# A change to a kernel

A Trainium2 kernel in raw Bass. Each change is traced through the code before it is run; then its result is given, and at the end why.

## The inputs

From the reference program:

~~~python
D_MODEL = 2048
BATCH = 1
SEQ = 256
DEPTH = 1
HEAD_DIM = 64
D_MIX = D_MODEL
N_MIX_HEADS = D_MIX // HEAD_DIM
N_CONV_GROUPS = N_MIX_HEADS // 4
N_FOX_HEADS = (N_MIX_HEADS - N_CONV_GROUPS) // 2
N_NSA_HEADS = N_MIX_HEADS - N_CONV_GROUPS - N_FOX_HEADS
NSA_GROUP = 4
N_NSA_KV = N_NSA_HEADS // NSA_GROUP
D_FOX = N_FOX_HEADS * HEAD_DIM
D_NSA = N_NSA_HEADS * HEAD_DIM
D_NSA_KV = N_NSA_KV * HEAD_DIM
D_CONV = N_CONV_GROUPS * HEAD_DIM
IN_SPLITS = (D_FOX, D_FOX, D_FOX, N_FOX_HEADS,
             D_NSA, D_NSA_KV, D_NSA_KV, D_NSA_KV, D_NSA_KV, D_NSA_KV, D_NSA_KV, 3 * N_NSA_HEADS,
             D_CONV, D_CONV)
D_IN = sum(IN_SPLITS)
D_FF = 4 * D_MODEL
Q_BLOCK = 128
CMP_LEN = 32
CMP_STRIDE = 16
SEL_LEN = 64
N_SEL = 16
WINDOW = 512
CONV_WIDTH = 31
N_BUCKETS = 32
MAX_DISTANCE = 128
EPS = 1e-6
NEG = -1e30
BIG = 1e9
kernel_name = "hybrid_fox_nsa_conformer_adaln_trunk"
_drawn_inputs = setup_inputs
def setup_inputs(seed: int = 0) -> dict:
    key = jax.random.key(seed)
    ks = jax.random.split(key, 24)
    n = jax.random.normal
    f32 = jnp.float32
    L, Dh = CMP_LEN, HEAD_DIM
    return {
        "x": n(ks[0], (BATCH, SEQ, D_MODEL), f32),
        "c": n(ks[1], (BATCH, D_MODEL), f32),
        "w_mod": n(ks[2], (DEPTH, D_MODEL, 6 * D_MODEL), f32) * (0.5 * D_MODEL ** -0.5),
        "b_mod": n(ks[3], (DEPTH, 6 * D_MODEL), f32) * 0.02,
        "norm1_g": 1.0 + 0.05 * n(ks[4], (DEPTH, D_MODEL), f32),
        "w_in": n(ks[5], (DEPTH, D_MODEL, D_IN), f32) * D_MODEL ** -0.5,
        "b_f": jax.random.uniform(ks[6], (DEPTH, N_FOX_HEADS), f32, 3.0, 6.0),
        "w_cmp_k": n(ks[7], (DEPTH, L, Dh, Dh), f32) * (L * Dh) ** -0.5,
        "w_cmp_v": n(ks[8], (DEPTH, L, Dh, Dh), f32) * (L * Dh) ** -0.5,
        "pos_cmp": n(ks[9], (DEPTH, L, Dh), f32) * 0.5,
        "conv_w": n(ks[10], (DEPTH, CONV_WIDTH, D_CONV), f32) * CONV_WIDTH ** -0.5,
        "conv_b": n(ks[11], (DEPTH, D_CONV), f32) * 0.02,
        "conv_ln_g": 1.0 + 0.05 * n(ks[12], (DEPTH, D_CONV), f32),
        "conv_ln_b": n(ks[13], (DEPTH, D_CONV), f32) * 0.02,
        "w_out": n(ks[14], (DEPTH, D_MIX, D_MODEL), f32) * D_MIX ** -0.5,
        "norm2_g": 1.0 + 0.05 * n(ks[15], (DEPTH, D_MODEL), f32),
        "w_mlp1": n(ks[16], (DEPTH, D_MODEL, D_FF), f32) * D_MODEL ** -0.5,
        "w_mlp2": n(ks[17], (DEPTH, D_FF, D_MODEL), f32) * D_FF ** -0.5,
        "rel_bias": n(ks[18], (N_BUCKETS, N_NSA_HEADS), f32) * 0.5,
        "final_g": 1.0 + 0.05 * n(ks[19], (D_MODEL,), f32),
    }
def setup_inputs(seed=0):
    import zlib
    import numpy as np
    out = dict(_drawn_inputs(seed))
    spreads = {}
    factors = {'norm1_g': 6.885,
     'b_f': 4.004,
     'conv_b': 29.718,
     'conv_ln_g': 24.863,
     'conv_ln_b': 62.929,
     'rel_bias': 2.702,
     'norm2_g': 4.973,
     'pos_cmp': 3.029}
    for name, (base, spread) in spreads.items():
        noise = np.random.default_rng([zlib.crc32(name.encode()), seed]).standard_normal(out[name].shape)
        drawn = base * np.exp(spread * noise) if base else spread * noise
        out[name] = __import__('jax').numpy.asarray(drawn.astype(out[name].dtype))
    for name, factor in factors.items():
        out[name] = (out[name] * factor).astype(out[name].dtype)
    return out
~~~

## The kernel

This version passes the check below. Parts that the changes do not touch are left out, as marked.

~~~python
import math
from contextlib import ExitStack
import numpy as np
import concourse.bass as bass
from concourse import mybir
P = 128
D = 2048
S = 256
TT = S // P
KT = D // P
FF = 4 * D
HD = 64
NFOX = 12
NNSA = 12
# ... lines 15 to 18 left out
CMP_LEN = 32
CONV_W = 31
CT = 4
D_CONV = CT * P
GW = 512
TAIL = 176
NB = 32
NEG = -1e30
SCALE = 8.0
EPS = 1e-6
QUARTERS = 4
HALVES = 8
N_IN = 11
# ... lines 32 to 35 left out
CA, CG, FV, FE, NQ, NS, NC, FA, FB, FC, TL = range(N_IN)
STRAIGHT = (FV, FE, TL)
OPEN_LONG = {FA: 3, FB: 0, FC: 1, TL: 2}
OPEN_LATE = {CA: 3, CG: 0, FV: 1, FE: 2}
UNITS = [(g, 0, 1, g % 4, True, g not in OPEN_LONG) for g in range(N_IN)]
# ... lines 41 to 44 left out
UNITS += [(g, 3, 1, i, True, True) for g, i in ((FA, 0), (FB, 1), (FC, 0))]
UNITS += [(g, 1, 3, i, True, True) for g, i in ((NQ, 1), (NS, 0), (NC, 1))]
UNITS += [(TL, 3, 1, 0, True, True)]
N_UNITS = len(UNITS)
COPIED = [u for u, (g, q, n, _, _, closed) in enumerate(UNITS) if closed and q + n < 4]
ADDED = [u for u, (g, q, n, _, _, closed) in enumerate(UNITS) if closed and q + n == 4]
BEFORE = [max((w for w in range(u) if UNITS[w][3] == UNITS[u][3]), default=None) for u in range(N_UNITS)]
IN_QUARTERS = [(g, q) for g, first, n, *_ in UNITS for q in range(first, first + n)]
N_IN_Q = len(IN_QUARTERS)
# ... lines 54 to 59 stand in the diff
G_OUT = N_IN
G_MLP = G_OUT + 4
N_GROUPS = G_MLP + 8 * QUARTERS
# ... lines 63 to 68 left out
TAP_HALF = FIRST_HALF[ADDED[1] + 1] + 6
FOX_AT = 72
FOX_STEPS = NFOX + 1
# ... lines 72 to 110 left out
def branch_of(a):
    return (a - NFOX) // 4 % 2
def head_of(a):
    return 4 * group_of(a) + a % 4
def pairs(step):
    first, count, t = (0, NFOX, step) if step < FOX_STEPS else (NFOX, 2 * NNSA, step - FOX_STEPS)
    if t % 2:
        return None, first + t - 1, None
    return first + t if t < count else None, None, first + t - 2 if t else None
MOD_FIRST = 8
# ... lines 121 to 127 stand in the diff
LATE_MODS = (4, 5, 6, 7, 9, 11, 12, 14, 15, 17, 18, 20)
assert MOD_FIRST + sum(MODS_AT.values()) == MOD_LATE
assert MOD_LATE + len(LATE_MODS) == MOD_G2
# ... lines 131 to 141 left out
def build(nc, x_d, c_d, crow_d, wmod_d, bcol_d, bmod_d, n1_d, n2_d, fg_d, main_d, tail_d, bf_d, wck_d, wcv_d, pos_d,
          convw_d, convb_d, lng_d, lnb_d, rel_d, onehot_d, out_d):
    f32, f32r = mybir.dt.float32, mybir.dt.float32r
    ALU, ACT, AX = mybir.AluOpType, mybir.ActivationFunctionType, mybir.AxisListType
    bias_scratch = nc.dram_tensor("bias_scratch", (NNSA, BPAD), f32, kind="Internal").ap()
    ctx = ExitStack()
    with ctx:
        def sb(name, shape, dt=f32, where=ctx):
            return where.enter_context(nc.sbuf_tensor(name, shape, dt))
        def sem(name):
            return ctx.enter_context(nc.semaphore(name))
        raw = [sb(f"raw{i}", [P, 4 * GW]) for i in range(4)]
        w_hi = [sb(f"w_hi{i}", [P, 2 * GW], f32r) for i in range(4)]
        w_lo = [sb(f"w_lo{i}", [P, 2 * GW], f32r) for i in range(4)]
        mod_raw = [sb(f"mod_raw{i}", [P, D]) for i in range(2)]
# ... lines 157 to 166 left out
        b_col = sb("b_col", [P, 4 * KT])
        seen = sb("seen", [P, 1])
        c_col = sb("c_col", [P, KT])
        c_tmp = sb("c_tmp", [P, KT])
        c_act = sb("c_act", [P, KT])
        n1 = sb("n1", [P, KT])
        n2 = sb("n2", [P, KT])
        scale_h = sb("scale_h", [P, KT])
        ssq = sb("ssq", [P, 3, TT, 4])
        mean_sq = sb("mean_sq", [P, TT])
        root = sb("root", [P, TT])
        rstd = sb("rstd", [P, TT])
        newton = sb("newton", [P, TT])
        bf_b = sb("bf_b", [P, NFOX])
        convw = sb("convw", [P, CT, CONV_W])
        convb = sb("convb", [P, CT])
        table = sb("table", [P, 3])
        lng = sb("lng", [P, CT])
        lnb = sb("lnb", [P, CT])
        pos_t = sb("pos_t", [P, CMP_LEN])
        rel_t = sb("rel_t", [NB, NNSA])
# ... lines 188 to 202 left out
        K = 1024
# ... lines 204 to 213 left out
        x_a = at("x_a", 0, [P, TT, D])
        sq_a = at("sq_a", 16 * K, [P, D])
        onehot = at("onehot", 24 * K, [NB, S])
# ... lines 217 to 248 left out
        y = at("y", 48 * K, [P, TT, D])
        y_out = [raw[i] for i in range(4)]
        p_cmp_t = z_t[:, 21:24, :]
        var_b, root_b, inv_b, newton_b = (conv_in[:, i, 0:S] for i in range(4))
        quad = [ctx.enter_context(nc.psum_tensor(f"quad{i}", [P, 4 * GW], f32)) for i in range(2)]
        pair = [quad[i // 2][:, i % 2 * 2 * GW:(i % 2 + 1) * 2 * GW] for i in range(4)]
# ... lines 255 to 262 stand in the diff
        hi_done = sem("hi_done")
        lo_done = sem("lo_done")
        pe_half = sem("pe_half")
# ... lines 266 to 269 left out
        mod_step = sem("mod_step")
# ... lines 271 to 274 left out
        act_sq = sem("act_sq")
        act_root = sem("act_root")
        dve_ms = sem("dve_ms")
        rstd_ok = sem("rstd_ok")
        xn_ok = sem("xn_ok")
        xn_act = sem("xn_act")
        late_ok = sem("late_ok")
        xt_ps = sem("xt_ps")
        xt_ok = sem("xt_ok")
        col_ok = sem("col_ok")
        h_ok = sem("h_ok")
# ... lines 286 to 341 left out
        y_ok = sem("y_ok")
        y_ok_act = sem("y_ok_act")
        y_out_s = sem("y_out_s")
# ... lines 345 to 350 stand in the diff
                return [(conv_in[:, :, CONV_W - 1:], by_feature)]
            if g == CG:
                return [(conv_y[:, :, :], by_feature)]
# ... lines 354 to 359 left out
            if g == TL:
# ... lines 361 to 366 left out
        def final_part(i):
            return i // 2, slice(i % 2 * (D // 2), (i % 2 + 1) * (D // 2))
        block = ctx.enter_context(nc.Block())
        @block.sync
        def _(sp):
# ... lines 372 to 408 stand in the diff
                        modulation(m, m % 2)
                        m += 1
                if turn == X2_TURN:
                    sp.wait_ge(mt_ps, 6)
                    for tt in range(TT):
                        sp.dma_start(x2[:, tt, :], x_d[tt * P:(tt + 1) * P, :]).then_inc(x2_in, 16)
# ... lines 415 to 429 left out
            sp.wait_ge(evac_dve, 4)
            sp.dma_start(acc[1][:, :], fg_d.to_broadcast([P, D])).then_inc(fg_in, 16)
            with sp.Fori(1, QUARTERS) as q:
                mlp_loads(q)
            for i in range(4):
                tt, half = i // 2, i % 2
                sp.wait_ge(y_ok_act if i % 2 else y_ok, i // 2 + 1)
                sp.dma_start(out_d[tt * P:(tt + 1) * P, half * D // 2:(half + 1) * D // 2],
                             y_out[i][:, 0:D // 2]).then_inc(y_out_s, 16)
            sp.wait_ge(y_out_s, 4 * 16)
        @block.gpsimd
        def _(pool):
# ... lines 442 to 466 left out
            for s in range(2):
                a = acc[1 - s]
                pool.wait_ge(mod_step, (1, MOD_G2 + 1)[s])
                nc.gpsimd.memset(a[:, :], 0.0).then_inc(acc_zero, 1)
                pool.wait_ge(acc_zero, s + 1)
                pool.dma_start(a[0:1, :], bmod_d[s:s + 1, :]).then_inc(acc_init[s], 16)
# ... lines 473 to 517 stand in the diff
                    A(h_f[b % 2][:, (k % 2) * S:(k % 2 + 1) * S], xn_t[:, k, :], ACT.Identity,
                      bias=m_sum[:, 2 * k:2 * k + 1], scale=scale_h[:, k:k + 1]).then_inc(h_ok, 1)
                act.wait_ge(h_ok, 2 * b + 2)
                A(act_hi[:, 2 * b:2 * b + 2, :], h_f[b % 2][:, :].rearrange("p (k t) -> p k t", k=2), ACT.Copy)\
                    .then_inc(h_hi, 1)
            def bias_rows():
                act.wait_ge(consts, 1)
                act.wait_ge(bias_ps, 1)
                A(bias_p[:, P - 1:P - 1 + S], aux[3][0:NNSA, 0:S], ACT.Copy, scale=SCALE).then_inc(bias_row, 1)
# ... lines 527 to 533 stand in the diff
            def conv_products(tap):
                if tap in SCALAR_TAPS:
                    i = SCALAR_TAPS.index(tap)
                    act.wait_ge(conv_sem, SCALAR_TAPS[i - 2] + 1 if i > 2 else 1)
                    for ct in range(CT):
                        dst = conv_y[:, ct, :] if tap == 0 else conv_p[i % 2][:, ct, :]
# ... lines 540 to 548 stand in the diff
                    last = A(score[a % 2][:, at:at + n], score[a % 2][:, at:at + n], ACT.Exp, scale=-1.0,
                             bias=neg_max[:, 2 * a + tt:2 * a + tt + 1],
                             accum_out=row_sum[:, 2 * a + tt:2 * a + tt + 1])
                last.then_inc(p_ready, 1)
            def copy_transposes(a):
# ... lines 554 to 556 left out
                A(prob_t[a % 2][:, :], head_bank[a % 2][:, 0:3 * P], ACT.Copy).then_inc(t_act, 1)
            def mix_hi(n):
                act.wait_ge(mt_ps, n + 1)
                dst = fox_hi[:, 2 * n:2 * n + 2, :] if n < 3 else nsa_hi[:, 2 * n - 6:2 * n - 4, :]
                A(dst, spare[:, :].rearrange("p (k t) -> p k t", k=2), ACT.Copy).then_inc(mt_hi, 1)
            def gate_piece(cg):
                act.wait_ge(pe_mod, cg + 1)
                A(acc[1][:, cg * GW:(cg + 1) * GW], spare[:, :], ACT.Copy).then_inc(gate_row, 1)
            def squares(n, cg, sums, junk):
                act.wait_ge(x2_sum, sums)
                for tt in range(TT):
                    A(junk[tt][:, cg * GW:(cg + 1) * GW], x2[:, tt, cg * GW:(cg + 1) * GW], ACT.Square,
# ... lines 569 to 580 stand in the diff
                if turn == TAP_HALF - 1:
                    act.wait_ge(evac_add, added(CG))
                    A(conv_y[:, :, :], conv_y[:, :, :], ACT.Sigmoid).then_inc(conv_sig, 1)
                if turn in H_AT:
                    scale_shift(H_AT[turn])
                if half is not None:
                    weight_hi_in(half)
                if step is not None:
                    scored, transposed, _ = pairs(step)
                    if scored is not None:
# ... lines 591 to 596 left out
                if turn in EARLY_TURNS:
                    i = 2 + EARLY_TURNS.index(turn)
                    act.wait_ge(pe_half, EARLY_END[i])
                    A(early[i - 2][:, :], pair[EARLY_PAIR[i]][:, :], ACT.Copy).then_inc(early_ok, 1)
                if turn == LF_TURN + 1:
                    act.wait_ge(evac_add, added(FE))
                    A(gate[:, :, :], val_n[:, :, COL_G:COL_G + 3 * NNSA], ACT.Sigmoid).then_inc(gate_ok, 1)
                    act.wait_ge(lf_in, 1)
                    A(lf[1][:, :, :], lf[1][:, :, :], ACT.Exp, scale=-1.0).then_inc(lf_exp, 1)
                if turn in MIX_TURNS:
                    mix_hi(MIX_TURNS.index(turn))
                if turn == NSA_TURN - PRE_ITEMS:
                    act.wait_ge(pe_half, IN_HALVES)
# ... lines 610 to 615 left out
                    A(k_swap[HD:P, :, :], z_t[0:HD, 18:21, :], ACT.Copy).then_inc(swap_ok, 1)
                    A(k_swap[0:HD, :, :], z_t[HD:P, 18:21, :], ACT.Copy).then_inc(swap_ok, 1)
                if turn == NSA_TURN:
                    act.wait_ge(ln_var, 1)
                    A(root_b, var_b, ACT.Sqrt).then_inc(ln_root, 1)
                if turn == NSA_TURN + 4:
                    act.wait_ge(ln_y, 1)
                    A(conv_in[:, :, 0:S], conv_y[:, :, :], ACT.Sigmoid).then_inc(ln_sig, 1)
                if turn == NSA_TURN + 6:
                    act.wait_ge(conv_fin, 1)
                    for b in range(2):
                        A(conv_hi[:, 2 * b:2 * b + 2, :], conv_y[:, 2 * b:2 * b + 2, :], ACT.Copy).then_inc(mc_hi, 1)
                if turn == NSA_TURN + 7:
                    act.wait_ge(cmp_x, 3)
                    A(p_cmp[:, :, :, 0:16], s_cmp[:, :, :, :], ACT.Exp, scale=1.0 / SCALE).then_inc(cmp_exp, 1)
# ... lines 631 to 639 left out
            act.wait_ge(dve_ms, 2)
            A(root[:, :], mean_sq[:, :], ACT.Sqrt).then_inc(act_root, 1)
            act.wait_ge(rstd_ok, 2)
            for n in range(2):
                cols = slice(n * (D // 2), (n + 1) * (D // 2))
                A(xn2[:, 1, cols], x2[:, 1, cols], ACT.Copy, scale=rstd[:, 1:2]).then_inc(xn_act, 1)
            act.wait_ge(col_ok, KT // 2 + 1)
            def scale_shift2(b, source):
                if b >= 2:
                    act.wait_ge(h2_ready, b - 1)
                for k in (2 * b, 2 * b + 1):
                    A(h2_f[b % 2][:, (k % 2) * S:(k % 2 + 1) * S], source[:, (k % 2) * S:(k % 2 + 1) * S],
                      ACT.Identity, bias=m_sum[:, 2 * KT + 2 * k:2 * KT + 2 * k + 1],
                      scale=scale_h[:, k:k + 1]).then_inc(h_ok, 1)
            def normalized(b):
# ... lines 655 to 657 left out
                else:
                    A(late_tile(b), aux[b % 2][:, :], ACT.Copy).then_inc(late_ok, 1)
            def first_relu(i):
                if i:
                    act.wait_ge(u_ready, i)
                A(relu[:, :], pair[UP_PAIR[i]][:, :], ACT.Relu).then_inc(up_used, 1)
            def copy_rest(q, i):
                act.wait_ge(u_ready, q * 4 + i)
                banks = quad[i % 2][:, :].rearrange("p (m h t) -> p m h t", m=4, h=2)
                A(relu[:, :].rearrange("p (k t) -> p k t", k=4), banks[:, :, 1, :], ACT.Copy).then_inc(up_copy, 1)
# ... lines 668 to 708 left out
            act.wait_ge(dve_ms, 3)
            A(root[:, :], mean_sq[:, :], ACT.Sqrt).then_inc(act_root, 1)
            act.wait_ge(rstd_ok, 3)
            act.wait_ge(y_gain, 4)
            for i in (1, 3):
                tt, cols = final_part(i)
                A(y_out[i][:, 0:D // 2], y[:, tt, cols], ACT.Copy, scale=rstd[:, tt:tt + 1]).then_inc(y_ok_act, 1)
        @block.tensor
        def _(pe):
            mm = nc.tensor.matmul
            def feature_rows(par, j, k, kk, begin, end):
                for m in range(4):
                    out = pair[par][:, m * S:(m + 1) * S]
                    cols = slice(kk * GW + m * P, kk * GW + (m + 1) * P)
# ... lines 723 to 727 left out
            def merged_rows(par, j, k, kk, begin, end):
                for m in range(4):
                    out = quad[par][:, m * GW:(m + 1) * GW]
                    cols = slice(kk * GW + m * P, kk * GW + (m + 1) * P)
# ... lines 732 to 736 left out
            def token_rows(par, j, k, kk, a_hi, a_lo, begin, end, width=GW):
                for tt in range(TT):
                    out = pair[par][:, tt * GW:tt * GW + width]
                    cols = slice(kk * width, (kk + 1) * width)
# ... lines 741 to 746 left out
            def up_group(g, par):
                for j in range(HALVES):
                    pe.wait_ge(lo_done, g * 8 + (j + 1))
# ... lines 750 to 752 left out
                    last.then_inc(pe_half, 1)
            def down_group(q, cg, gates=False):
                g = q * 8 + (G_MLP + 4 + cg)
                for j in range(HALVES):
                    if gates and j == 6:
                        pe.wait_ge(up_used, 4 * QUARTERS)
                        pe.wait_ge(mod_step, 6 * KT + 1)
                        rows(0, [aux[n][:, :] for n in range(4)])
                    pe.wait_ge(u_ready, q * 4 + (j // 2 + 1))
                    pe.wait_ge(lo_done, g * 8 + (j + 1))
# ... lines 763 to 765 left out
                    last.then_inc(pe_half, 1)
            def half_in(n):
# ... lines 768 to 775 left out
                pe.wait_ge(lo_done, n + 1)
                for kk in range(2):
# ... lines 778 to 780 left out
                    if g in STRAIGHT:
                        last = token_rows(at, n, k, kk, act_hi, act_lo, begin, end, TAIL if g == TL else GW)
                    else:
                        last = feature_rows(at, n, k, kk, begin, end)
                last.then_inc(pe_half, 1)
            def rows(a, banks):
                for cg in range(4):
# ... lines 788 to 795 stand in the diff
                    for tt in range(TT):
                        k = 2 * b + kk
# ... lines 798 to 803 stand in the diff
                if i >= 2 and j == 0:
                    pe.wait_ge(evac_add, added((NC, TL)[i - 2]))
                elif i < 2 and j == 0:
                    pe.wait_ge(early_ok, i + 1)
                elif i == 2 and j == 6:
                    pe.wait_ge(t_act, NFOX + 2 * NNSA)
                elif i == 3 and j == 6:
# ... lines 811 to 816 left out
                pe.wait_ge(lo_done, n + 1)
# ... lines 818 to 822 left out
                last.then_inc(pe_half, 1)
# ... lines 824 to 830 left out
            def scores(first):
# ... lines 832 to 835 left out
                else:
                    pe.wait_ge(t_act, first)
# ... lines 838 to 884 left out
            def mix_transposes(n):
                if n < 3:
                    pe.wait_ge(o_used, n + 1)
                    source = mix_f[:, :, 4 * n * HD:4 * (n + 1) * HD]
                else:
                    pe.wait_ge(mix_done, n - 2)
                    source = mix_n[:, :, 4 * (n - 3) * HD:4 * (n - 2) * HD]
# ... lines 892 to 912 left out
            def gate_rows(cg):
                pe.wait_ge(mod_step, MOD_H2 + 1)
                mm(spare[:, :], ones[:, :], acc[1][:, cg * GW:(cg + 1) * GW], start=True, stop=True)\
                    .then_inc(pe_mod, 1)
            for slot, (half, step) in enumerate(SLOTS):
                if step is not None:
                    scored, transposed, summed = pairs(step)
                    if summed is not None:
                        outputs(summed)
                        outputs(summed + 1)
                    if scored is not None:
                        scores(scored)
                    if transposed is not None:
# ... lines 926 to 936 stand in the diff
                if slot == MIX_SLOTS[0]:
                    pe.wait_ge(f_sb, 1)
                    mix_transposes(0)
                if slot == MIX_SLOTS[1]:
                    pe.wait_ge(mix_ready, 1)
                    mix_transposes(1)
                if slot == MIX_SLOTS[2]:
                    pe.wait_ge(mix_ready, 2)
                    mix_transposes(2)
                if slot == NSA_SLOT - 2:
# ... lines 947 to 1004 left out
                if slot == NSA_SLOT + 22:
                    pe.wait_ge(gate_row, 4)
                    compressed_outputs(2)
                if slot == MIX_SLOTS[5]:
                    pe.wait_ge(mix_mul, 6)
                    mix_transposes(5)
                if half is not None:
                    if half < IN_HALVES:
                        half_in(half)
                    else:
# ... lines 1015 to 1021 stand in the diff
                elif b >= KT // 4 + 2:
                    pe.wait_ge(late_ok, b - 1 - KT // 4)
                for kk in range(2):
# ... lines 1025 to 1029 left out
            def first_up():
                normalized(0)
                for n, (i, j) in enumerate(FIRST_UP):
# ... lines 1033 to 1039 left out
                    pe.wait_ge(lo_done, G_MLP * 8 + n + 1)
# ... lines 1041 to 1043 left out
                    last.then_inc(pe_half, 1)
# ... lines 1045 to 1066 left out
        def _(dve):
            v = nc.vector
            TS, TTn, STT = v.tensor_scalar, v.tensor_tensor, v.scalar_tensor_tensor
            chain = [0]
            def link(ins):
                ins.then_inc(dve_c, 1)
                chain[0] += 1
                dve.wait_ge(dve_c, chain[0])
            def weight_lo(g, j, width=GW):
                dve.wait_ge(hi_done, g * 8 + (j + 1))
                TTn(w_lo[j % 4][:, 0:2 * width], block_half(raw, j, width),
                    w_hi[j % 4][:, 0:2 * width].bitcast(f32), ALU.subtract).then_inc(lo_done, 1)
            def modulation_column(m, src, full, arrivals):
                dve.wait_ge(full, arrivals)
                col = m if m < MOD_G1 else m - KT
                v.tensor_tensor_reduce(out=src[:, :], in0=src[:, :], in1=acc[0][:, :], scale=1.0, scalar=0.0,
                                       op0=ALU.mult, op1=ALU.add, accum_out=m_col[:, col:col + 1])\
                    .then_inc(mod_step, 1)
            def modulation_row(m, k, gate, src, full, arrivals, first=False):
                dve.wait_ge(full, arrivals)
                if first:
                    dve.wait_ge(acc_init[gate], 16)
                dve.wait_ge(mod_step, m + 1)
                out = acc[1 - gate][:, :]
# ... lines 1091 to 1097 stand in the diff
                    modulation_column(m, *source)
            def scale_shift(first, count, done, gain, at):
                dve.wait_ge(mod_step, done + 1)
                cols = slice(2 * first, 2 * (first + count))
                link(TTn(m_sum[:, cols], m_col[:, cols], b_col[:, cols], ALU.add))
# ... lines 1103 to 1111 stand in the diff
                link(TTn(newton[:, :], newton[:, :], mean_sq[:, :], ALU.mult))
                link(TS(newton[:, :], newton[:, :], -0.5, 1.5, ALU.mult, ALU.add))
                TTn(rstd[:, :], rstd[:, :], newton[:, :], ALU.mult).then_inc(rstd_ok, 1)
            dve.wait_ge(c_sig, 1)
            TTn(c_act[:, :], c_tmp[:, :], c_col[:, :], ALU.mult)
            TTn(acc[0][:, :], acc[1][:, :], acc[0][:, :], ALU.mult).then_inc(mod_step, 1)
            dve.wait_ge(mod_step, 1)
            def split_h(b):
                dve.wait_ge(h_hi, b + 1)
                src = h_f[b % 2][:, :].rearrange("p (k t) -> p k t", k=2)
# ... lines 1122 to 1134 stand in the diff
                v.tensor_copy(act_hi[:, 2 * b:2 * b + 2, :], src).then_inc(h_hi, 1)
                dve.wait_ge(h_hi, KT // 2 + b + 1)
                TTn(act_lo[:, 2 * b:2 * b + 2, :], src, act_hi[:, 2 * b:2 * b + 2, :].bitcast(f32),
                    ALU.subtract).then_inc(h2_ready, 1)
            def add_tap(tap):
# ... lines 1140 to 1143 left out
                elif tap in VECTOR_TAPS:
                    dve.wait_ge(conv_sem, tap)
                    for ct in range(CT):
                        last = STT(conv_y[:, ct, :], conv_in[:, ct, tap:tap + S], convw[:, ct, tap:tap + 1],
                                   conv_y[:, ct, :], ALU.mult, ALU.add)
                    last.then_inc(conv_sem, 1)
                elif tap > 0:
                    n = SCALAR_TAPS.index(tap)
                    dve.wait_ge(conv_tap, n + 1)
# ... lines 1153 to 1159 stand in the diff
                last.then_inc(evac_add, 1)
            def bias_of(h, tt):
                n = (tt + 1) * P
# ... lines 1163 to 1178 left out
            def outputs(unit):
# ... lines 1180 to 1195 left out
                else:
# ... lines 1197 to 1199 left out
                    if group_of(a):
                        TTn(out, out, t, ALU.add).then_inc(mix_done, 1)
# ... lines 1202 to 1204 left out
            def compress_inputs(n):
                dve.wait_ge(evac_add, added(NC))
                dve.wait_ge(pe_half, IN_HALVES)
                dst, tokens, blocks = ((0, 0, 16), (1, 16, 15))[n]
                for odd in range(2):
                    src = z_t[odd * HD:(odd + 1) * HD, 21:24, :]
# ... lines 1211 to 1229 left out
            def mix_lo(n):
                dve.wait_ge(mt_hi, n + 1)
                hi, lo, k = (fox_hi, fox_lo, 2 * n) if n < 3 else (nsa_hi, nsa_lo, 2 * n - 6)
                TTn(lo[:, k:k + 2, :], spare[:, :].rearrange("p (k t) -> p k t", k=2),
                    hi[:, k:k + 2, :].bitcast(f32), ALU.subtract).then_inc(mix_ready, 1)
            upd3 = upd[:, :].rearrange("p (t n) -> p t n", t=TT)
            bank3 = [pair[i][:, :].rearrange("p (t n) -> p t n", t=TT) for i in range(4)]
            def out_residual(i):
                dve.wait_ge(pe_half, OUT_END[i])
# ... lines 1239 to 1241 left out
                cols = slice(i * GW, (i + 1) * GW)
                gated(bank3[OUT_PAIR[i]], acc[1], cols, i)
                dve.wait_ge(evac_dve, i + 1)
                TTn(x2[:, :, cols], x2[:, :, cols], upd3, ALU.add).then_inc(x2_sum, 1)
            def early3(i):
                return early[i - 2][:, :].rearrange("p (t n) -> p t n", t=TT)
            def early_gated(i):
                dve.wait_ge(early_ok, i - 1)
                dve.wait_ge(gate_row, 4)
                cols = slice(i * GW, (i + 1) * GW)
                link(TTn(early3(i), early3(i), view(acc[1][:, cols], [[0, TT], [1, GW]]), ALU.mult))
            def early_residual(i):
                cols = slice(i * GW, (i + 1) * GW)
                link(TTn(x2[:, :, cols], x2[:, :, cols], early3(i), ALU.add))
            def gated(bank3, row, cols, done):
                gate3 = view(row[:, cols], [[0, TT], [1, GW]])
                if done:
                    dve.wait_ge(x2_sum, done)
# ... lines 1260 to 1267 stand in the diff
                if step is not None:
                    scored, _, summed = pairs(step)
                    if scored is not None:
                        bias_scores(scored)
                        bias_scores(scored + 1)
# ... lines 1273 to 1279 stand in the diff
                if half is not None:
                    weight_lo_in(half)
                if 0 < turn - TAP_HALF - 1 < CONV_W:
                    add_tap(turn - TAP_HALF - 1)
                if turn - 1 in H_AT:
                    split_h(H_AT[turn - 1])
                if turn == LF_TURN:
                    dve.wait_ge(small_in, 16 * N_SMALL)
# ... lines 1288 to 1290 left out
                if turn == LF_TURN + 2:
# ... lines 1292 to 1302 left out
                    STT(log_f[:, :, :], s, -2.0, lf[0][:, :, :], ALU.mult, ALU.add).then_inc(lf_ok, 1)
# ... lines 1304 to 1324 left out
                if turn == NSA_TURN:
                    dve.wait_ge(ln_ps, 2)
                    TS(var_b, spare[:, S:2 * S], EPS, None, ALU.add).then_inc(ln_var, 1)
# ... lines 1328 to 1415 left out
            dve.wait_ge(rstd_ok, 2)
            for n in range(2):
                cols = slice(n * (D // 2), (n + 1) * (D // 2))
                TS(xn2[:, 0, cols], x2[:, 0, cols], rstd[:, 0:1], None, ALU.mult).then_inc(xn_ok, 1)
            def first_square(i):
# ... lines 1421 to 1427 left out
                TTn(u_lo[:, tiles, :], r3, u_hi[:, tiles, :].bitcast(f32), ALU.subtract).then_inc(u_ready, 1)
            def up_sum(q, i):
# ... lines 1430 to 1432 left out
                TTn(r3, r3, banks[:, :, 0, :], ALU.add).then_inc(up_used, 1)
                dve.wait_ge(up_used, q * 4 + (i + 1))
                STT(relu[:, :], relu[:, :], 0.0, relu[:, :], ALU.max, ALU.mult).then_inc(up_square, 1)
            def up_rest(q, i):
                tiles = slice(4 * i, 4 * i + 4)
                dve.wait_ge(u_cast, q * 4 + (i - 3))
                TTn(u_lo[:, tiles, :], relu[:, :].rearrange("p (k t) -> p k t", k=4),
                    u_hi[:, tiles, :].bitcast(f32), ALU.subtract).then_inc(u_ready, 1)
            def down_sum(q, cg, first=False):
                cols = slice(cg * GW, (cg + 1) * GW)
                dve.wait_ge(pe_half, q * 64 + 8 * (G_MLP + 4 + cg + 1))
                if first:
                    v.tensor_copy(y[:, :, cols], bank3[cg]).then_inc(evac_dve, 1)
                else:
                    dve.wait_ge(evac_dve, q * 4 + (cg + 1))
                    TTn(y[:, :, cols], y[:, :, cols], bank3[cg], ALU.add).then_inc(evac_dve, 1)
            def gate_y():
                dve.wait_ge(gate_row, 8)
                dve.wait_ge(evac_dve, 4 + 4 * (QUARTERS - 1))
                for cg in range(4):
                    cols = slice(cg * GW, (cg + 1) * GW)
                    link(TTn(y[:, :, cols], y[:, :, cols], view(acc[0][:, cols], [[0, TT], [1, GW]]), ALU.mult))
                    TTn(x2[:, :, cols], x2[:, :, cols], y[:, :, cols], ALU.add).then_inc(x2_sum, 1)
                    yield
            def down_last(cg):
                cols = slice(cg * GW, (cg + 1) * GW)
                done = 4 * QUARTERS + cg + 1
                dve.wait_ge(pe_half, 8 * (N_GROUPS - 4 + cg + 1))
                gated(bank3[cg], acc[0], cols, 8 + cg)
                dve.wait_ge(evac_dve, done)
                TTn(x2[:, :, cols], x2[:, :, cols], upd3, ALU.add).then_inc(x2_sum, 1)
# ... lines 1464 to 1466 left out
            def mlp_quarter(q, final=False):
                gating = gate_y()
                for i in range(8):
                    for j in range(HALVES):
# ... lines 1471 to 1474 left out
                        if j == 4 and i == 0:
                            down_sum(q - 1, 3, isinstance(q, int) and q == 1)
# ... lines 1477 to 1481 left out
                            next(gating)
                        weight_lo(q * 8 + (G_MLP + i), j)
                        if i < 4 and j == 3:
# ... lines 1485 to 1491 stand in the diff
                if n == 5:
                    split_h2(3)
                if n - 1 in LATE_H:
# ... lines 1495 to 1498 left out
                if n % 8 == 4 and n // 8 >= 5:
                    down_sum(0, n // 8 - 5, first=True)
# ... lines 1501 to 1516 left out
            dve.wait_ge(rstd_ok, 3)
            dve.wait_ge(y_gain, 4)
            for i in (0, 2):
                tt, cols = final_part(i)
                TS(y_out[i][:, 0:D // 2], y[:, tt, cols], rstd[:, tt:tt + 1], None, ALU.mult).then_inc(y_ok, 1)
# ... lines 1522 to 1602 left out
~~~

## The check

Each version is built for the chip and then run in the instruction-level simulator with its race detector on. The run must end, and the outputs must be finite and agree with the reference within bounds. A version can fail by a data race, a semaphore race, a deadlock, NaN or inf, wrong values, a read of memory that it has not written, or a refusal by the build. The simulator fills memory that was never written with NaN and refuses most reads of bytes that still belong to an earlier tile.

## Change 1, to the kernel above

~~~diff
--- before.py
+++ after.py
@@ -54,6 +54,10 @@
 FIRST_HALF = [2 * sum(unit[2] for unit in UNITS[:u]) for u in range(N_UNITS + 1)]
 HALF_AT = [(u, j) for u, unit in enumerate(UNITS) for j in range(2 * unit[2])]
 IN_HALVES = 2 * N_IN_Q
+HALF_AT[0:8] = [(n % 4, n // 4) for n in range(8)]
+UNIT_END = [5 + u if u < 4 else FIRST_HALF[u + 1] for u in range(N_UNITS)]
+FIRST_MODS = 4
+RAW_LOADS = (1, 1, 2, 2)
 assert N_IN_Q == 4 * N_IN
 def added(g):
     return 1 + [UNITS[u][0] for u in ADDED].index(g)
@@ -121,7 +125,7 @@
 MOD_G1 = 2 * KT
 MOD_H2 = 3 * KT
 MOD_G2 = 5 * KT
-MODS_AT = {2 * q + 1: 1 + (q in (3, 8)) for q in range(30) if q != 14}
+MODS_AT = {4: 1, 6: 1} | {2 * q + 1: 1 + (q in (3, 8)) for q in range(2, 30) if q != 14}
 MODS_AT |= {FOX_AT + AHEAD + t: 1 for t in range(1, 13)}
 MODS_AT |= {NSA_TURN + t: 1 for t in (0, 1, 2, 3, 4, 5, 6, 7, 9, 11, 12, 14, 16, 18, 20, 22, 24)}
 MOD_LATE = 68
@@ -255,8 +259,10 @@
         aux = [pair[2 + i // 2][:, i % 2 * GW:(i % 2 + 1) * GW] for i in range(4)]
         head_bank, o_bank, spare = aux[0:2], aux[2], aux[3]
         c_in = sem("c_in")
+        col_in = sem("col_in")
+        part_in = [sem(f"part_in{i}") for i in range(4)]
         small_in = sem("small_in")
-        x_in = sem("x_in")
+        x_in = [sem(f"x_in{i}") for i in range(TT)]
         consts = sem("consts")
         raw_full = [sem(f"raw_full{i}") for i in range(4)]
         mod_full = [sem(f"mod_full{i}") for i in range(2)]
@@ -345,6 +351,8 @@
         N_SMALL = 10
         def block_half(tensor, j, width):
             return tensor[(j // 2) % 4][:, (j % 2) * 2 * width:(j % 2 + 1) * 2 * width]
+        def first_half(n):
+            return raw[n % 4][:, n // 4 * 2 * GW:(n // 4 + 1) * 2 * GW]
         def results_of(g, bank):
             by_feature = bank[:, :].rearrange("p (k t) -> p k t", k=4)
             if g == CA:
@@ -372,37 +380,57 @@
             def weights(g, q):
                 sp.wait_ge(lo_done, (g - 1) * 8 + 2 * q + 2)
                 sp.dma_start(raw[q][:, :], main_d[g * 4 + q, :, :]).then_inc(raw_full[q], 16)
-            def weights_in(n):
-                sp.wait_ge(mod_step, MOD_FIRST - 4 + n + 2)
-                sp.dma_start(raw[n][:, :], main_d[n, :, :]).then_inc(raw_full[n], 16)
+            def first_part(n):
+                if n in (2, 3):
+                    sp.wait_ge(mod_step, n + 2)
+                sp.dma_start(first_half(n), main_d[n % 4, :, n // 4 * 2 * GW:(n // 4 + 1) * 2 * GW])\
+                    .then_inc(part_in[n] if n < 4 else raw_full[n - 4], 16)
             def modulation(m, slot):
-                if not (isinstance(m, int) and m < MOD_FIRST + 2):
-                    sp.wait_ge(mod_step, m)
+                sp.wait_ge(mod_step, m - 2 if isinstance(m, int) and m < 6 else m)
                 sp.dma_start(mod_raw[slot][:, :], wmod_d[m, :, :]).then_inc(mod_full[slot], 16)
+            sp.dma_start(c_col[:, :], c_d).then_inc(c_in, 16)
             sp.dma_start(acc[0][:, :], crow_d.to_broadcast([P, D])).then_inc(c_in, 16)
-            sp.dma_start(c_col[:, :], c_d).then_inc(c_in, 16)
-            sp.dma_start(n1[:, :], n1_d).then_inc(c_in, 16)
-            sp.dma_start(b_col[:, :], bcol_d).then_inc(c_in, 16)
+            for m in range(2):
+                sp.dma_start(mod_raw[m][:, :], wmod_d[m, :, :]).then_inc(mod_full[m], 16)
             for tt in range(TT):
-                sp.dma_start(x_a[:, tt, :], x_d[tt * P:(tt + 1) * P, :]).then_inc(x_in, 16)
-            for m in range(MOD_FIRST):
-                if m >= 4:
-                    sp.wait_ge(mod_step, m - 4 + 2)
-                sp.dma_start(raw[m % 4][:, :], wmod_d[m, :, :]).then_inc(raw_full[m % 4], 16)
+                sp.dma_start(x_a[:, tt, :], x_d[tt * P:(tt + 1) * P, :]).then_inc(x_in[tt], 16)
+            sp.dma_start(n1[:, :], n1_d).then_inc(col_in, 16)
+            sp.dma_start(b_col[:, :], bcol_d).then_inc(col_in, 16)
+            for m in range(2, 4):
+                sp.dma_start(raw[m][:, :], wmod_d[m, :, :]).then_inc(raw_full[m], 16)
+            first_part(0)
+            first_part(1)
+            loads = [(n2[:, :], n2_d),
+                     (rel_t[:, :], rel_d), (onehot[:, :], onehot_d),
+                     (bf_b[:, :], bf_d.to_broadcast([P, NFOX])), (convw[:, :, :], convw_d),
+                     (convb[:, :], convb_d), (lng[:, :], lng_d), (lnb[:, :], lnb_d),
+                     (pos_t[0:HD, :], pos_d), (pos_t[HD:P, :], pos_d)]
+            assert len(loads) == N_SMALL
+            for dst, src in loads:
+                sp.dma_start(dst, src).then_inc(small_in, 16)
+            modulation(4, 0)
+            first_part(2)
+            modulation(5, 1)
+            first_part(3)
+            modulation(6, 0)
+            first_part(4)
+            modulation(7, 1)
+            for n in range(5, 8):
+                first_part(n)
+            for n in range(2):
+                modulation(MOD_FIRST + n, n)
             def next_quarter(r):
-                sp.wait_ge(lo_done, 2 * (r - 4) + 2)
+                sp.wait_ge(lo_done, r + 1 if r < 8 else 2 * (r - 4) + 2)
                 g, q = IN_QUARTERS[r] if r < N_IN_Q else (None, None)
                 if g == TL:
                     sp.dma_start(raw[r % 4][:, 0:4 * TAIL], tail_d[q, :, :]).then_inc(raw_full[r % 4], 16)
                 else:
                     sp.dma_start(raw[r % 4][:, :], main_d[r, :, :]).then_inc(raw_full[r % 4], 16)
-            for n in range(4):
-                weights_in(n)
-                if n < 2:
-                    modulation(MOD_FIRST + n, n)
             m = MOD_FIRST + 2
             for turn, (half, _) in enumerate(TURNS):
-                if half is not None and half % 2:
+                if half is not None and 4 <= half < 8:
+                    next_quarter(half)
+                elif half is not None and half >= 8 and half % 2:
                     next_quarter(half // 2 + 4)
                 for _ in range(MODS_AT.get(turn, 0)):
                     if m < MOD_G2:
@@ -473,45 +501,45 @@
         @block.scalar
         def _(act):
             A = nc.scalar.activation
-            act.wait_ge(c_in, 4 * 16)
+            act.wait_ge(c_in, 2 * 16)
             A(c_tmp[:, :], c_col[:, :], ACT.Sigmoid)
             A(acc[1][:, :], acc[0][:, :], ACT.Sigmoid).then_inc(c_sig, 1)
-            loads = [(n2[:, :], n2_d),
-                     (rel_t[:, :], rel_d), (onehot[:, :], onehot_d),
-                     (bf_b[:, :], bf_d.to_broadcast([P, NFOX])), (convw[:, :, :], convw_d),
-                     (convb[:, :], convb_d), (lng[:, :], lng_d), (lnb[:, :], lnb_d),
-                     (pos_t[0:HD, :], pos_d), (pos_t[HD:P, :], pos_d)]
-            for dst, src in loads:
-                act.dma_start(dst, src).then_inc(small_in, 16)
-            assert len(loads) == N_SMALL
             def sqrt_table(n):
                 act.wait_ge(c_sig, 1)
                 A(table[:, n:n + 1], c_tmp[:, 0:1], ACT.Sqrt)
             sqrt_table(0)
-            act.wait_ge(x_in, 16 * TT)
-            for n in range(4 * TT):
-                tt, cg = n % TT, n // TT
-                A(sq_a[:, n * GW // 2:(n + 1) * GW // 2].bitcast(mybir.dt.bfloat16),
-                  x_a[:, tt, cg * GW:(cg + 1) * GW], ACT.Square, accum_out=ssq[:, 0, tt, cg:cg + 1])\
-                    .then_inc(act_sq, 1)
+            for tt in range(TT):
+                act.wait_ge(x_in[tt], 16)
+                A(sq_a[:, tt * (D // 2):(tt + 1) * (D // 2)].bitcast(mybir.dt.bfloat16), x_a[:, tt, :], ACT.Square,
+                  accum_out=ssq[:, 0, tt, 0:1]).then_inc(act_sq, 1)
             act.wait_ge(dve_ms, 1)
             A(root[:, :], mean_sq[:, :], ACT.Sqrt).then_inc(act_root, 1)
-            act.wait_ge(rstd_ok, 1)
-            for tt in range(TT):
-                A(x_a[:, tt, :], x_a[:, tt, :], ACT.Copy, scale=rstd[:, tt:tt + 1]).then_inc(xn_ok, 1)
-            for b in range(KT // 2):
+            def scale_x(half):
+                act.wait_ge(rstd_ok, 1)
+                cols = slice(half * (D // 2), (half + 1) * (D // 2))
+                for tt in range(TT):
+                    A(x_a[:, tt, cols], x_a[:, tt, cols], ACT.Copy, scale=rstd[:, tt:tt + 1]).then_inc(xn_ok, 1)
+            def copy_x(b):
                 act.wait_ge(xt_ps, b + 1)
                 A(xn_t[:, 2 * b:2 * b + 2, :], aux[b % 2][:, :].rearrange("p (k t) -> p k t", k=2),
                   ACT.Copy).then_inc(xt_ok, 1)
+            def first_hi(n):
+                act.wait_ge(part_in[n], 16)
+                A(w_hi[n][:, :], first_half(n), ACT.Copy).then_inc(hi_done, 1)
             def weight_hi(g, j, width=GW):
-                act.wait_ge(raw_full[j // 2], (g + (1 + MOD_FIRST // 4)) * 16)
-                if not (isinstance(g, int) and g == 0 and j < 4):
-                    act.wait_ge(pe_half, g * 8 + j - 3)
+                act.wait_ge(raw_full[j // 2], (g + RAW_LOADS[j // 2]) * 16)
+                act.wait_ge(pe_half, g * 8 + j - 3)
                 A(w_hi[j % 4][:, 0:2 * width], block_half(raw, j, width), ACT.Copy).then_inc(hi_done, 1)
             def weight_hi_in(n):
-                weight_hi(n // 8, n % 8, TAIL if n < IN_HALVES and UNITS[HALF_AT[n][0]][0] == TL else GW)
+                if n < 8:
+                    act.wait_ge(raw_full[n % 4], 16 * RAW_LOADS[n % 4])
+                    act.wait_ge(pe_half, n - 3)
+                    A(w_hi[n % 4][:, :], first_half(n), ACT.Copy).then_inc(hi_done, 1)
+                else:
+                    weight_hi(n // 8, n % 8, TAIL if n < IN_HALVES and UNITS[HALF_AT[n][0]][0] == TL else GW)
             def scale_shift(b):
                 act.wait_ge(col_ok, b + 1)
+                act.wait_ge(xt_ok, b + 1)
                 if b >= 2:
                     act.wait_ge(h_ready, b - 1)
                 for k in (2 * b, 2 * b + 1):
@@ -527,7 +555,7 @@
                 act.wait_ge(bias_row, 1)
                 act.dma_start(bias_scratch[:, :], bias_p[:, :]).then_inc(bias_out, 16)
             def copy_result(u):
-                act.wait_ge(pe_half, FIRST_HALF[u + 1])
+                act.wait_ge(pe_half, UNIT_END[u])
                 for dst, src in results_of(UNITS[u][0], pair[UNITS[u][3]]):
                     last = A(dst, src, ACT.Copy)
                 last.then_inc(evac_act, 1)
@@ -540,9 +568,21 @@
                         last = A(dst, conv_in[:, ct, tap:tap + S], ACT.Copy if tap else ACT.Identity,
                                  scale=convw[:, ct, tap:tap + 1], bias=0.0 if tap else convb[:, ct:ct + 1])
                     last.then_inc(conv_tap, 1)
-            for b in range(2):
-                scale_shift(b)
-                weight_hi_in(b)
+            scale_x(0)
+            copy_x(0)
+            copy_x(1)
+            first_hi(0)
+            scale_shift(0)
+            first_hi(1)
+            copy_x(2)
+            copy_x(3)
+            first_hi(2)
+            scale_x(1)
+            first_hi(3)
+            for b in range(4, 8):
+                copy_x(b)
+            bias_rows()
+            scale_shift(1)
             def exp_scores(a):
                 act.wait_ge(s_biased, a + 1)
                 for tt, (at, n) in enumerate(((0, P), (P, S))):
@@ -569,12 +609,10 @@
                       accum_out=ssq[:, n, tt, cg:cg + 1]).then_inc(act_sq, 1)
             junk = [xn2[:, tt, :] for tt in range(TT)]
             for turn, (half, step) in enumerate(TURNS):
-                if turn < 2:
+                if turn < FIRST_MODS:
                     continue
-                if turn == 5:
-                    bias_rows()
                 for u in COPIED:
-                    if turn == FIRST_HALF[u + 1] + 3:
+                    if turn == UNIT_END[u] + 3:
                         if u == COPIED[0]:
                             act.wait_ge(bias_out, 16)
                         copy_result(u)
@@ -788,8 +826,8 @@
                     last = mm(banks[cg], ones[:, :], acc[a][:, cg * GW:(cg + 1) * GW], start=True, stop=True)
                 last.then_inc(pe_mod, 1)
             pe.wait_ge(consts, 1)
-            pe.wait_ge(xn_ok, TT)
-            for b in range(KT // 2):
+            def x_transposes(b):
+                pe.wait_ge(xn_ok, 2 if b < 4 else 4)
                 if b >= 2:
                     pe.wait_ge(xt_ok, b - 1)
                 for kk in range(2):
@@ -798,6 +836,8 @@
                         last = nc.tensor.transpose(aux[b % 2][:, kk * S + tt * P:kk * S + (tt + 1) * P],
                                                    x_a[:, tt, k * P:(k + 1) * P], ident[:, :])
                 last.then_inc(xt_ps, 1)
+            for b in range(4):
+                x_transposes(b)
             def half_out(n):
                 i, j = OUT_ITEMS[n - IN_HALVES]
                 at = EARLY_PAIR[i] if i >= 2 and j < 3 else OUT_PAIR[i]
@@ -926,11 +966,12 @@
                         transposes(transposed)
                         transposes(transposed + 1)
                 if slot == 2:
+                    for b in range(4, 8):
+                        x_transposes(b)
                     pe.wait_ge(small_in, 16 * N_SMALL)
                     mm(spare[0:NNSA, 0:S], rel_t[:, :], onehot[:, :], start=True, stop=True).then_inc(bias_ps, 1)
-                if slot == FIRST_HALF[2]:
                     pe.wait_ge(xt_ok, KT // 2)
-                if slot == FIRST_HALF[3]:
+                if slot == 3:
                     pe.wait_ge(bias_row, 1)
                 if slot == F_SLOT:
                     forget_sums()
@@ -1015,7 +1056,7 @@
                         half_out(half)
             def normalized(b):
                 half = 1 if b < KT // 4 else 2
-                pe.wait_ge(xn_ok, TT + half)
+                pe.wait_ge(xn_ok, 2 * TT + half)
                 pe.wait_ge(xn_act, half)
                 if 2 <= b < KT // 4 + 2:
                     pe.wait_ge(h_ok, 2 * (KT // 2 + b - 1))
@@ -1091,7 +1132,7 @@
                 STT(out, src[:, :], c_act[:, bass.ds(k, 1)], out, ALU.mult, ALU.add).then_inc(mod_step, 1)
             def later_modulation(m):
                 n = m - MOD_FIRST
-                source = (mod_raw[n % 2], mod_full[n % 2], 16 * (n // 2 + 1))
+                source = (mod_raw[n % 2], mod_full[n % 2], 16 * (n // 2 + 4))
                 if MOD_G1 <= m < MOD_H2:
                     modulation_row(m, m - MOD_G1, 0, *source, first=m == MOD_G1)
                 else:
@@ -1103,9 +1144,11 @@
                 STT(scale_h[:, at:at + count], view(m_sum[:, cols], [[2, count]], 1), 1.0, gain[:, at:at + count],
                     ALU.add, ALU.mult).then_inc(col_ok, 1)
             def inverse_rms(n):
-                dve.wait_ge(act_sq, 4 * TT * (n + 1))
-                link(v.tensor_reduce(newton[:, :], ssq[:, n, :, :], AX.X, ALU.add))
-                TS(mean_sq[:, :], newton[:, :], 1.0 / D, EPS, ALU.mult, ALU.add).then_inc(dve_ms, 1)
+                dve.wait_ge(act_sq, TT + 4 * TT * n)
+                total = ssq[:, 0, :, 0] if n == 0 else newton[:, :]
+                if n:
+                    link(v.tensor_reduce(newton[:, :], ssq[:, n, :, :], AX.X, ALU.add))
+                TS(mean_sq[:, :], total, 1.0 / D, EPS, ALU.mult, ALU.add).then_inc(dve_ms, 1)
                 dve.wait_ge(act_root, n + 1)
                 link(v.reciprocal(rstd[:, :], root[:, :]))
                 link(TTn(newton[:, :], rstd[:, :], rstd[:, :], ALU.mult))
@@ -1122,13 +1165,30 @@
                 TTn(act_lo[:, 2 * b:2 * b + 2, :], src, act_hi[:, 2 * b:2 * b + 2, :].bitcast(f32),
                     ALU.subtract).then_inc(h_ready, 1)
             def weight_lo_in(n):
-                weight_lo(n // 8, n % 8, TAIL if n < IN_HALVES and UNITS[HALF_AT[n][0]][0] == TL else GW)
-            for m in range(MOD_FIRST):
-                if m == 2:
-                    inverse_rms(0)
-                modulation_column(m, raw[m % 4], raw_full[m % 4], 16 * (m // 4 + 1))
-                if m % 4 == 3:
-                    scale_shift(m // 2 - 1, 2, m + 1, n1, m // 2 - 1)
+                if n < 8:
+                    dve.wait_ge(hi_done, n + 1)
+                    TTn(w_lo[n % 4][:, :], first_half(n), w_hi[n % 4][:, :].bitcast(f32), ALU.subtract)\
+                        .then_inc(lo_done, 1)
+                else:
+                    weight_lo(n // 8, n % 8, TAIL if n < IN_HALVES and UNITS[HALF_AT[n][0]][0] == TL else GW)
+            modulation_column(0, mod_raw[0], mod_full[0], 16)
+            modulation_column(1, mod_raw[1], mod_full[1], 16)
+            inverse_rms(0)
+            modulation_column(2, raw[2], raw_full[2], 16)
+            modulation_column(3, raw[3], raw_full[3], 16)
+            dve.wait_ge(col_in, 2 * 16)
+            scale_shift(0, 2, 4, n1, 0)
+            weight_lo_in(0)
+            split_h(0)
+            weight_lo_in(1)
+            modulation_column(4, mod_raw[0], mod_full[0], 32)
+            weight_lo_in(2)
+            modulation_column(5, mod_raw[1], mod_full[1], 32)
+            weight_lo_in(3)
+            modulation_column(6, mod_raw[0], mod_full[0], 48)
+            modulation_column(7, mod_raw[1], mod_full[1], 48)
+            scale_shift(2, 2, 8, n1, 2)
+            split_h(1)
             def split_h2(b):
                 dve.wait_ge(h_ok, KT + 2 * b + 2)
                 src = h2_f[b % 2][:, :].rearrange("p (k t) -> p k t", k=2)
@@ -1153,7 +1213,7 @@
                     dve.wait_ge(conv_sem, tap)
                     TTn(conv_y[:, :, :], conv_y[:, :, :], conv_p[n % 2][:, :, :], ALU.add).then_inc(conv_sem, 1)
             def add_result(u):
-                dve.wait_ge(pe_half, FIRST_HALF[u + 1])
+                dve.wait_ge(pe_half, UNIT_END[u])
                 dve.wait_ge(evac_act, 1 + [UNITS[c][0] for c in COPIED].index(UNITS[u][0]))
                 for dst, src in results_of(UNITS[u][0], pair[UNITS[u][3]]):
                     last = TTn(dst, dst, src, ALU.add)
@@ -1260,8 +1320,8 @@
                 TTn(upd3, bank3, gate3, ALU.mult).then_inc(evac_dve, 1)
             m = MOD_FIRST
             for turn, (half, step) in enumerate(TURNS):
-                if turn < 2:
-                    split_h(turn)
+                if turn < FIRST_MODS:
+                    continue
                 if turn == 8:
                     dve.wait_ge(bias_out, 16)
                     link(v.memset(conv_in[:, :, 0:CONV_W - 1], 0.0))
@@ -1273,7 +1333,7 @@
                     if summed is not None and summed % 4 == 2:
                         outputs(summed // 4)
                 for u in ADDED:
-                    if turn == FIRST_HALF[u + 1] + 3:
+                    if turn == UNIT_END[u] + 3:
                         add_result(u)
                 if turn == TAP_HALF:
                     add_tap(-1)
@@ -1485,7 +1545,7 @@
                             gate2_row(q, i)
             def gate2_row(q, i, first=False):
                 modulation_row(q * 4 + (5 * KT + i), q * 4 + i, 1, mod_raw[i % 2], mod_full[i % 2],
-                               q * 32 + 16 * ((5 * KT - MOD_FIRST + i) // 2 + 1), first)
+                               q * 32 + 16 * ((5 * KT - MOD_FIRST + i) // 2 + 4), first)
             for b in range(3):
                 split_h2(b)
             for n in range(4, 8 * HALVES):
~~~

### Trace

1. Hunks in order.
- Tables: `HALF_AT[0:8]` becomes `(n % 4, n // 4)`, plus `UNIT_END`, `FIRST_MODS`, `RAW_LOADS`. `MODS_AT` moves two columns from turns 1 and 3 to 4 and 6.
- Semaphores: `col_in`, `part_in[4]`, `x_in[2]`. New view `first_half(n)`.
- SP: new load order, small loads taken over from ACT, new `next_quarter` wait.
- ACT: one square per `tt`, `scale_x` in halves, `first_hi`, `copy_x` interleaved, `bias_rows` earlier, turns 0 to 3 skipped.
- PE: `x_transposes` 0..3 before the slots and 4..7 at slot 2, waits at slots 2 and 3, `xn_ok` base 4.
- DVE: `mod_full` offset 4, `inverse_rms` counts, new straight prologue, `UNIT_END`.

2. Halves and weights. Half n belongs to unit n%4, j=n//4. `first_half(n)` is columns n//4*1024 onward of raw[n%4], loaded from `main_d[n % 4]`, which is quarter 0 of that unit. Half 5 is unit 1, j=1, k=2,3, second half of raw[1]. Unit u<4 finishes with half 4+u, so pe_half=5+u, equal to `UNIT_END`. For u=4, FIRST_HALF[5]=10, as before. The indices agree.

3. Are the modulation counts right? The acc multiply gives mod_step 1 and column m raises it to m+2. mod_raw[0] holds m=0, 4, 6, 8, so mod_full[0] reads 16, 32, 48, 64. DVE waits 16, 32, 48, then 16*(0//2+4)=64. Slot 1 holds 1, 5, 7, 9 likewise. Reuse: m=4 waits 2 (column 0 done), m=5 waits 3, m=6 waits 6 (column 4), m=7 waits 7, m=8 waits 8 (column 6). Each overwrite follows its reader, and two loads of one semaphore are never in flight together.

4. Raw slots. raw[2] and raw[3] take columns 2 and 3 first. `first_part(2)` waits mod_step 4, which is column 2 done; n=3 waits 5. raw_full[2] counts 16 for the column and 32 for `first_part(6)`; raw_full[0] counts 16 for `first_part(4)`. `RAW_LOADS` = (1,1,2,2) fits the waits for n=4..7. Then `next_quarter(4)` waits lo_done 5, so halves 0 and 4, both in raw[0], are split; r=7 waits 8. For r=8 the wait is 10, halves 8 and 9. At n=8, g=1: raw_full[0] must be 32, reached by `next_quarter(4)`; raw_full[2] at j=4 must be 48, its third load. MLP groups add one load each, so the formula continues.

5. Can w_hi or w_lo be overwritten while PE reads? Halves 0..3 fill the four slots for the first time. Half 4 waits `pe_half, n - 3` = 1. DVE writes w_lo[0] only after hi_done 5, which stands behind that wait. Closed by that line.

6. Normalization. Two squares raise act_sq to 2; `inverse_rms(0)` waits TT=2. Each later round adds 8: n=1 waits 10, n=2 waits 18. `sq_a[:, tt*1024:...]` seen as bf16 has 2048 elements, the width of x_a. Only `ssq[:, 0, :, 0]` is read for n=0, and both entries are written. `newton` is not read before the squaring link writes it. `scale_x(0)` gives xn_ok 2 for columns 0..1023; transposes b=0..3 use k up to 7, ending at column 1023. b≥4 waits 4. The later wait becomes 4+half, matching four increments.

7. PSUM. aux[0] and aux[1] are pair[2]; spare is the upper half of pair[3]. At slots 0 and 1 PE writes pair[0] and pair[1]. Taking slots 0..3 as halves 0..3, the late transposes come before half 2, which writes pair[2]; `pe.wait_ge(xt_ok, KT // 2)` lets ACT finish its reads first. Half 3 writes pair[3] after `bias_row` 1, which ACT raises after reading aux[3]. Between transposes, b=4 waits xt_ok 3, the copy of b=2. No bank is shared unguarded here.

8. Is there a cycle? ACT: scale_x(0) waits rstd_ok, needing DVE columns 0 and 1 from free loads. copy_x(0), copy_x(1) need xn_ok and consts, by way of PE. first_hi(0) has part_in[0]. scale_shift(0) needs col_ok 1, after columns 0..3 and col_in. DVE then does weight_lo 0, split_h(0), weight_lo 1; ACT reaches first_hi(1) without waiting for split_h. SP meets m=6 waiting mod_step 6, raised by column 4, whose load was issued earlier. copy_x(4) needs PE slot 2, after halves 0 and 1, which need lo_done 2 and block 0. bias_rows needs bias_ps, issued at slot 2 after the transposes. scale_shift(1) needs col_ok 2 from columns 4..7; DVE reaches those without needing block 1. split_h(1) waits h_hi 2, then turn 4 begins. PE half 4 is the first half that needs block 1. Does half 1 ask for h_ready 2? Its wait is in the lines left out of `half_in`; by its k it needs block 0 only. On the printed lines no cycle forms.

9. Evacuation. Copies of units 0..3 now fall at turns 8..11, unit 4 at 13, still in COPIED order. Half 8 writes pair[0] again; copy_result(0) comes at turn 8 before that turn's weight copy and needs pe_half 5 and bias_out, both attainable. The reuse wait itself is among the lines left out. DVE's conv_in memset at turn 8 still waits bias_out, which is behind the last x_a transposes.

10. Moved loads. n1 and b_col are read by DVE after `dve.wait_ge(col_in, 2 * 16)`. c_col and acc[0] are covered by c_in 32 and c_sig. rel_t and onehot stand behind small_in 160 on PE. xn_t is now read with the added `act.wait_ge(xt_ok, b + 1)`. MODS_AT keeps its sum, 4 and 6 replacing 1 and 3, so the asserts hold; DVE starts at turn 4 with m=8, where the first one is due.

11. Longer lives. x_a columns 1024 onward and onehot are read after h_f and act_hi are first written. Where h_f lies is in lines left out; the printed layout gives x_a 0..16K, sq_a to 24K, onehot at 24K, with no printed overlap. That stays open without a finding.

12. Forecast. No fault follows from the printed lines. The riskiest access is half 2 into pair[2] straight after the late transposes, closed by `pe.wait_ge(xt_ok, KT // 2)`; next is the reload of raw[2], closed by `sp.wait_ge(mod_step, n + 2)`. What remains is the unprinted `half_in` waits on block readiness and on bank reuse, and the unprinted aliases. A pass is expected.

Verdict before the run: it passes the check (chance of passing: 80 in 100).

### Result

The version passed the check.

## Why change 1 passed

A near version failed with a data race:

~~~text
RaceCondition: Single-core race (core 0)
READ(xn_t_62) without proper synchronization with prior op WRITE(xn_t_62) which is Activation instruction #9, but this READ is only synchronized with Activation instructions through #8.
Prior Instruction I-949 : ACT Activation wait:S[xt_ps]>=1 out=[dt.float32@xn_t_62_set:[[4096, 128], [1, 512]]] in=[dt.float32@quad1_set:[[2048, 128], [1, 512]], 0, 1, 0] func=ActivationFunctionType.Copy  update:S[xt_ok]++1
[cut]
~~~

From that version to this one:

~~~diff
--- before.py
+++ after.py
@@ -58,5 +58,5 @@
 UNIT_END = [5 + u if u < 4 else FIRST_HALF[u + 1] for u in range(N_UNITS)]
 FIRST_MODS = 4
-RAW_LOADS = (2, 2, 3, 3)
+RAW_LOADS = (1, 1, 2, 2)
 assert N_IN_Q == 4 * N_IN
 def added(g):
@@ -261,4 +261,5 @@
         c_in = sem("c_in")
         col_in = sem("col_in")
+        part_in = [sem(f"part_in{i}") for i in range(4)]
         small_in = sem("small_in")
         x_in = [sem(f"x_in{i}") for i in range(TT)]
@@ -384,5 +385,5 @@
                     sp.wait_ge(mod_step, n + 2)
                 sp.dma_start(first_half(n), main_d[n % 4, :, n // 4 * 2 * GW:(n // 4 + 1) * 2 * GW])\
-                    .then_inc(raw_full[n % 4], 16)
+                    .then_inc(part_in[n] if n < 4 else raw_full[n - 4], 16)
             def modulation(m, slot):
                 sp.wait_ge(mod_step, m - 2 if isinstance(m, int) and m < 6 else m)
@@ -524,5 +525,5 @@
                   ACT.Copy).then_inc(xt_ok, 1)
             def first_hi(n):
-                act.wait_ge(raw_full[n], 16 * (RAW_LOADS[n] - 1))
+                act.wait_ge(part_in[n], 16)
                 A(w_hi[n][:, :], first_half(n), ACT.Copy).then_inc(hi_done, 1)
             def weight_hi(g, j, width=GW):
@@ -539,4 +540,5 @@
             def scale_shift(b):
                 act.wait_ge(col_ok, b + 1)
+                act.wait_ge(xt_ok, b + 1)
                 if b >= 2:
                     act.wait_ge(h_ready, b - 1)
~~~

The riskiest read is in `scale_shift`. ACT reads `xn_t[:, k, :]`, which ACT itself wrote in `copy_x`. This version calls `scale_shift(0)` when only two of the eight copies, `copy_x(0)` and `copy_x(1)`, have been issued, with `first_hi(0)` between. The line that keeps it right is `act.wait_ge(xt_ok, b + 1)`.

The near version lacked that line. The other lines that differ give `first_part(0)` to `first_part(3)` semaphores of their own and change the counts to match; they touch no access of `xn_t`, so they are not what the message reports. Its message names the write as ACT instruction #9. Counted from the start: two sigmoids, `sqrt_table(0)`, two squares, the root, two `scale_x(0)` copies, then `copy_x(0)` as ninth, with `xt_ps>=1` and `xt_ok`++. The reader was ordered only through #8, the second `xn_ok` copy, which returns to ACT through PE and `xt_ps`.

In the kernel before change 1 all eight copies came before the first `scale_shift`. The last waited `xt_ps` 8, and PE's block 7 had waited `xt_ok` 6, so block 0's copy was already ordered. Here `copy_x(1)` waits `xt_ps` 2, and `x_transposes(1)` waits on no `xt_ok`, because of `if b >= 2`.

The deciding rule comes from the message: queue order on ACT does not order a write before a later read. The Trainium skill's VectorE page agrees: it measured stale same-engine reads, a ScalarE accumulator output used as the next `scale` among them. This exact pair on a chip: not run.

The trace in hindsight. The forecast was right. The deciding place gets one clause in step 10: "xn_t is now read with the added `act.wait_ge(xt_ok, b + 1)`". That names the closing line, but not that writer and reader share ACT, nor that the old order of copies had supplied the ordering. Step 1 leaves the wait out, and step 12 ranks pair[2] and raw[2] as the riskiest instead. The counts in steps 3, 4, 6 and 9 recompute: `mod_full` 64, `raw_full[2]` 48, `act_sq` 10 and 18, copies at turns 8 to 11. Steps 8, 9 and 11 left open the unprinted `half_in` wait, the bank-reuse wait and the aliases; the pass settles these for the simulator only.

To carry over. When a change interleaves an engine's copies with its own reads of their results, check each moved read for a semaphore wait on its producing write. Look for waits the old order had supplied by way of another engine.
